# A change to a kernel

A Trainium2 kernel in Tile. Each change is traced through the code before it is run; then its result is given, and at the end why.

## The inputs

From the reference program:

~~~python
D_MODEL = 1024
BATCH = 1
SEQ = 256
DEPTH = 2
HEAD_DIM = 64
ROPE_DIM = HEAD_DIM // 4
ROPE_THETA = 500000.0
Q_BLOCK = 128
LN_EPS = 1e-5
DIFF_HEADS = 4
NSA_HEADS = 8
NSA_KV_HEADS = 2
NSA_CMP_LEN = 32
NSA_CMP_STRIDE = 16
NSA_CMP_HIDDEN = 256
NSA_SEL_LEN = 64
NSA_TOPK = 8
NSA_WINDOW = 512
NSA_Q_BLOCK = 64
NSA_N_BRANCH = 3
NSA_BIG = 1e4
NEG = -1e30
FOX_HEADS = D_MODEL // HEAD_DIM
FOX_WIDTH = FOX_HEADS * HEAD_DIM
D_FF = 4 * D_MODEL
ALPHA = (2 * DEPTH) ** 0.25
BETA = (8 * DEPTH) ** -0.25
N_EVEN = (DEPTH + 1) // 2
N_ODD = DEPTH // 2
DIFF_QK = DIFF_HEADS * 2 * HEAD_DIM
DIFF_V = DIFF_HEADS * 2 * HEAD_DIM
NSA_Q = NSA_HEADS * HEAD_DIM
NSA_KV = NSA_KV_HEADS * HEAD_DIM
EVEN_SPLITS = (DIFF_QK, DIFF_QK, DIFF_V, NSA_Q, NSA_KV, NSA_KV, NSA_KV, NSA_KV, NSA_KV, NSA_KV, NSA_HEADS * NSA_N_BRANCH)
EVEN_COLS = sum(EVEN_SPLITS)
EVEN_MIX = DIFF_V + NSA_Q
ODD_SPLITS = (FOX_WIDTH, FOX_WIDTH, FOX_WIDTH, FOX_HEADS)
ODD_COLS = sum(ODD_SPLITS)
DEPTH_2 = 1
def setup_inputs(seed=0):
    out = dict(first_inputs(seed))
    for name, value in second_inputs(seed + 1).items():
        if name != "x":
            out[name + "_2"] = value
    return out
def setup_inputs(seed=0):
    import zlib
    import numpy as np
    out = dict(_drawn_inputs(seed))
    spreads = {}
    factors = {'diff_subln': 3.785,
     'nsa_pe': 3.171,
     'nsa_cmp_b1': 5.353,
     'norm1_g_2': 2.817,
     'attn_sink_2': 64.0}
    for name, (base, spread) in spreads.items():
        noise = np.random.default_rng([zlib.crc32(name.encode()), seed]).standard_normal(out[name].shape)
        drawn = base * np.exp(spread * noise) if base else spread * noise
        out[name] = __import__('jax').numpy.asarray(drawn.astype(out[name].dtype))
    for name, factor in factors.items():
        out[name] = (out[name] * factor).astype(out[name].dtype)
    return out
~~~

## The kernel

This version passes the check below. Parts that the changes do not touch are left out, as marked.

~~~python
import math
from contextlib import ExitStack
import numpy as np
import concourse.bass as bass
import concourse.tile as tile
from concourse import mybir
from concourse._compat import with_exitstack
F32 = mybir.dt.float32
F32R = mybir.dt.float32r
BF16 = mybir.dt.bfloat16
I32 = mybir.dt.int32
AF = mybir.ActivationFunctionType
ALU = mybir.AluOpType
AX = mybir.AxisListType
P = 128
S = 256
D = 1024
ALPHA = 4.0 ** 0.25
NEG = -1e30
NE = 64
def constants():
    c = {}
# ... lines 23 to 33 left out
    col = np.tile(np.arange(64), 4).astype(np.float32)
# ... lines 35 to 47 left out
    U = (np.arange(S)[:, None] <= np.arange(S)[None]).astype(np.float32)
# ... lines 49 to 63 left out
def tile_net(ctx: ExitStack, tc: tile.TileContext, a, out, dbg=None):
    nc = tc.nc
    te, ve, se, ge, sy = nc.tensor, nc.vector, nc.scalar, nc.gpsimd, nc.sync
    x_in = a["x"][0]
    def dump(name, ap):
        if dbg and name in dbg:
            sy.dma_start(dbg[name], ap)
    def bc(ap, *shape):
        return ap.to_broadcast(list(shape))
    cp = ctx.enter_context(tc.tile_pool(name="cp", bufs=1))
    PSUM = bass.MemoryType.PSUM
    pmm = ctx.enter_context(tc.tile_pool(name="pmm", bufs=2, space=PSUM))
    ptp = ctx.enter_context(tc.tile_pool(name="ptp", bufs=2, space=PSUM))
    sm = ctx.enter_context(tc.tile_pool(name="sm", bufs=4))
    xp = ctx.enter_context(tc.tile_pool(name="xp", bufs=2))
    cur = {}
    def ps(tag):
        pool = {"mm": pmm, "tp": ptp}.get(tag) or cur[tag]
        return pool.tile([P, 512], F32, tag=tag, name="ps_" + tag)
    class psum_phase:
        def __init__(self, **tags):
            self.tags = tags
        def __enter__(self):
            self.es = ExitStack()
            cur.clear()
            for t, n in self.tags.items():
                cur[t] = self.es.enter_context(tc.tile_pool(name="p" + t, bufs=n, space=PSUM))
        def __exit__(self, *e):
            self.es.close()
    ident = cp.tile([P, P], F32, name="ident")
    ge.memset(ident, 0.0)
    ge.affine_select(out=ident, in_=ident, compare_op=ALU.not_equal, fill=1.0, base=0,
                     pattern=[[-1, P]], channel_multiplier=1)
    identb = cp.tile([P, P], BF16, name="identb")
    ve.tensor_copy(identb, ident)
    eps5 = cp.tile([P, 2], F32, name="eps5")
    ve.memset(eps5[:, 0:1], 1e-5)
    ve.memset(eps5[:, 1:2], 1e-6)
    x = xp.tile([P, 2, D], F32, tag="x", name="x0")
    for tb in range(2):
        sy.dma_start(x[:, tb], x_in[tb * P:(tb + 1) * P, :])
    def const(name, shape, src=None):
        t = cp.tile(shape, F32, name="c_" + name)
        sy.dma_start(t, a[name] if src is None else src)
        return t
# ... lines 109 to 113 left out
    maskb = cp.tile([P, 2, P], BF16, name="maskb")
    ve.tensor_copy(maskb, masks)
    dense = ctx.enter_context(ExitStack())
    xtp = dense.enter_context(tc.tile_pool(name="xtp", bufs=1))
    raw = dense.enter_context(tc.tile_pool(name="raw", bufs=5))
    hlp = dense.enter_context(tc.tile_pool(name="hlp", bufs=4))
    def load(src, k, n):
        t = raw.tile([P, k, n], F32, tag="raw", name="raw")
        sy.dma_start(t, src)
        return t
    def split(v, k, n):
        h = hlp.tile([P, k, n], F32R, tag="wh", name="wh")
        l = hlp.tile([P, k, n], F32R, tag="wl", name="wl")
        se.activation(h, v, AF.Copy)
        ve.tensor_tensor(l, v, h.bitcast(F32), op=ALU.subtract)
        return h, l
    def mm3(o, xh, xl, wh, wl, start, stop):
        te.matmul(o, xh, wh, start=start, stop=False, skip_group_check=True)
        te.matmul(o, xl, wh, start=False, stop=False, skip_group_check=True)
        te.matmul(o, xh, wl, start=False, stop=stop, skip_group_check=True)
# ... lines 134 to 146 left out
    def split_T(xx, xh, xl):
        for tb in range(2):
            for q in range(2):
                b = ps("tp")
                for j in range(4):
                    te.transpose(b[:, j * P:(j + 1) * P], xx[:, tb, (4 * q + j) * P:(4 * q + j + 1) * P], ident)
                hv = xh[:, 4 * q:4 * q + 4, tb * P:(tb + 1) * P]
                bv = b.rearrange("p (j t) -> p j t", j=4)
                se.activation(hv, bv, AF.Copy)
                ve.tensor_tensor(xl[:, 4 * q:4 * q + 4, tb * P:(tb + 1) * P], bv, hv.bitcast(F32), op=ALU.subtract)
    def xT_tiles():
        xh = xtp.tile([P, 8, S], F32R, tag="xh", name="xh")
        xl = xtp.tile([P, 8, S], F32R, tag="xl", name="xl")
        return xh, xl
    lns = ctx.enter_context(ExitStack())
    lnp = lns.enter_context(tc.tile_pool(name="lnp", bufs=1))
    def load_ln(layer, i):
        g = lnp.tile([P, D], F32, tag="lng", name="lng")
        b = lnp.tile([P, D], F32, tag="lnb", name="lnb")
        sy.dma_start(g, bc(a["ln_gain"][layer, i:i + 1, :], P, D))
        sy.dma_start(b, bc(a["ln_bias"][layer, i:i + 1, :], P, D))
        return g, b
    def ln(acc, xx, gb):
        g, b = gb
        y = xp.tile([P, 2, D], F32, tag="x", name="xn")
        for tb in range(2):
            st = sm.tile([P, 2, 6], F32, tag="st", name="st")
# ... lines 174 to 177 left out
            mv = sm.tile([P, 4], F32, tag="mv", name="mv")
# ... lines 179 to 185 left out
    def mlp(xh, xl, wup, wdn, mp):
        acc = [[ps("acc") for _ in range(2)] for _ in range(2)]
        def up(c):
# ... lines 189 to 202 left out
            hh = mp.tile([P, 4, S], F32R, tag="hh", name="hh")
            hl = mp.tile([P, 4, S], F32R, tag="hl", name="hl")
            for i in range(2):
                rr = mp.tile([P, 512], F32, tag="rr", name="rr")
                sq = mp.tile([P, 512], F32, tag="sq", name="sq")
# ... lines 208 to 212 left out
            return hh, hl
        def down(c, hh, hl):
            for r in range(2):
                r0 = c * 512 + r * 256
                t = load(wdn[r0:r0 + 256, :].rearrange("(k p) f -> p k f", p=P), 2, D)
                for k in range(2):
                    fb = 2 * r + k
                    wh, wl = split(t[:, k, :].rearrange("p (a b) -> p a b", a=2), 2, 512)
                    for tb in range(2):
                        s = slice(tb * P, tb * P + P)
                        for hf in range(2):
                            mm3(acc[tb][hf], hh[:, fb, s], hl[:, fb, s], wh[:, hf, :], wl[:, hf, :],
                                c == 0 and fb == 0, c == 7 and fb == 3)
# ... lines 226 to 232 left out
        return acc
    def out_part(mh, ml, w, hf, r, pt, first, last):
        t = load(w[r * 512:(r + 1) * 512, hf * 512:(hf + 1) * 512].rearrange("(k p) f -> p k f", p=P), 4, 512)
        for h2 in range(2):
            wh, wl = split(t[:, 2 * h2:2 * h2 + 2, :], 2, 512)
            for k in range(2):
                kt = 4 * r + 2 * h2 + k
                for tb in range(2):
                    s = slice(tb * P, tb * P + P)
                    mm3(pt[tb], mh[:, kt, s], ml[:, kt, s], wh[:, k, :], wl[:, k, :],
                        first and h2 == 0 and k == 0, last and h2 == 1 and k == 1)
    def rope16(v, H, tb, ap):
        t = ap.tile([P, 8, 16], F32, tag="ropet", name="ropet")
        r = rope[:, tb]
        ge.tensor_tensor(t[:, :H, 0:8], v[:, :, 8:16], bc(r[:, None, 16:24], P, H, 8), op=ALU.mult)
        ge.tensor_tensor(t[:, :H, 8:16], v[:, :, 0:8], bc(r[:, None, 24:32], P, H, 8), op=ALU.mult)
        ge.tensor_tensor(v[:, :, 0:16], v[:, :, 0:16], bc(r[:, None, 0:16], P, H, 16), op=ALU.mult)
        ge.tensor_tensor(v[:, :, 0:16], v[:, :, 0:16], t[:, :H, :], op=ALU.add)
    def to_T(dst, src, n, tb, eng):
        b = ps("tp")
        for j in range(n):
            te.transpose(b[:, j * P:(j + 1) * P], src[:, j * P:(j + 1) * P], ident)
        bv = b[:, :n * P].rearrange("p (j t) -> p j t", j=n)
        o = dst[:, :, tb * P:(tb + 1) * P]
        if eng is se:
            se.copy(o, bv)
        else:
            ve.tensor_copy(o, bv)
    def scores(q, k0, k1, ap, extra=None):
        pt = ap.tile([P, 2, 384], F32, tag="pt", name="pt")
        l = sm.tile([P, 2, 2], F32, tag="l", name="l")
        m = sm.tile([P, 2, 4], F32, tag="m", name="m")
# ... lines 265 to 281 left out
    def p_T(pv, ap, eng):
        b = ps("tp")
        for j in range(3):
            te.transpose(b[:, j * P:(j + 1) * P], pv[:, j * P:(j + 1) * P], ident)
        t = ap.tile([P, 384], F32, tag="pT", name="pT")
        if eng is se:
            se.copy(t, b[:, :384])
        else:
            ve.tensor_copy(t, b[:, :384])
        return t
    def hl_evac(b, mh, ml):
        se.activation(mh, b, AF.Copy)
        ve.tensor_tensor(ml, b, mh.bitcast(F32), op=ALU.subtract)
    def pv_pair(b, pts, v, start):
        for tb in range(2):
            for h in range(2):
                o = b[h * 64:h * 64 + 64, tb * P:S]
                te.matmul(o, v(h, tb), pts[h][:, tb * S:tb * S + S - tb * P], start=start and tb == 0, stop=False,
                          skip_group_check=True)
    xh, xl = xT_tiles()
    split_T(x, xh, xl)
    W = a["w_in_even"][0]
    def mix_tiles(mixp):
        return (mixp.tile([P, 8, S], F32R, tag="mh", name="mh"), mixp.tile([P, 8, S], F32R, tag="ml", name="ml"))
    with ExitStack() as es:
        mh, ml = mix_tiles(es.enter_context(tc.tile_pool(name="mix0", bufs=1)))
        ap = es.enter_context(tc.tile_pool(name="at0", bufs=2))
        a1 = es.enter_context(tc.tile_pool(name="at0s", bufs=1))
        gb = load_ln(0, 0)
        pe_sb = a1.tile([32, P], F32, name="pe_sb")
        sy.dma_start(pe_sb, a["nsa_pe"][0].rearrange("j (a b) d -> (j a) (b d)", b=2))
        b1_sb = a1.tile([64, 256], F32, name="b1_sb")
        for j in range(2):
            sy.dma_start(b1_sb[32 * j:32 * j + 32, :], bc(a["nsa_cmp_b1"][0, j:j + 1, :], 32, 256))
        w2_sb = a1.tile([P, 2, 2, 64], F32, name="w2_sb")
        sy.dma_start(w2_sb, a["nsa_cmp_w2"][0].rearrange("j (k p) d -> p j k d", p=P))
        lp = a1.tile([P, 256], F32, name="lp")
        sy.dma_start(lp, bc(a["diff_lambda"][0:1].rearrange("o a b -> o (a b)"), P, 256))
        g08 = a1.tile([P, P], F32, name="g08")
        sy.dma_start(g08, bc(a["diff_subln"][0:1, :], P, P))
        ve.tensor_scalar(g08, g08, 0.8, None, op0=ALU.mult)
        lt = sm.tile([P, 2, 64], F32, tag="lt", name="lt", bufs=1)
        lpv = lp.rearrange("p (a b c) -> p a b c", a=2, b=2)
        ve.tensor_mul(lt, lpv[:, :, 0, :], lpv[:, :, 1, :])
        ls = sm.tile([P, 4], F32, tag="ls", name="ls", bufs=1)
# ... lines 327 to 330 left out
        peT = a1.tile([P, 2, 16], F32, name="peT")
# ... lines 332 to 340 left out
        for br in ("s", "w"):
            kT[br] = a1.tile([P, 2, S], F32, name="kT" + br)
            v_sb[br] = a1.tile([P, 2, P], F32, name="v" + br)
        def kv_branch(br, psrc, tb):
            kd = ap.tile([P, 2, 2, 64], F32, tag="kd", name="kd")
            ve.tensor_copy(kd, bc(psrc[:, 0:128].rearrange("p (g d) -> p g d", g=2)[:, :, None, :], P, 2, 2, 64))
            rope16(kd.rearrange("p g e d -> p (g e) d"), 4, tb, ap)
            se.copy(v_sb[br][:, tb, :], psrc[:, 128:256])
            to_T(kT[br], kd.rearrange("p g e d -> p (g e d)"), 2, tb, ve)
        CT = [a1.tile([P, 16, 2, 16], F32, name=f"CT{j}") for j in range(2)]
        ptc = [ps("s") for _ in range(2)]
        for tb in range(2):
            h = ap.tile([P, 4, 2, 64], F32, tag="hc", name="hc")
# ... lines 354 to 370 left out
        gate = a1.tile([P, 2, 24], F32, name="gate")
        for tb in range(2):
            kv_branch("w", c2[tb][:, 0:256], tb)
            se.activation(gate[:, tb], c2[tb][:, 256:280], AF.Exp, scale=-1.0)
        ve.tensor_scalar(gate, gate, 1.0, None, op0=ALU.add)
        ve.reciprocal(gate, gate)
        gv = gate.rearrange("p t (h b) -> p t h b", b=3)
        def qk_chunk(c0, scale, name):
            pt = proj(xh, xl, W, c0, 512)
            T = a1.tile([P, 4, S], F32, name=name)
            for tb in range(2):
                h = ap.tile([P, 8, 64], F32, tag="hq", name="hq")
                se.activation(h.rearrange("p h d -> p (h d)"), pt[tb], AF.Copy, scale=scale)
                rope16(h, 8, tb, ap)
                to_T(T, h.rearrange("p h d -> p (h d)"), 4, tb, ve)
            return T
# ... lines 387 to 394 left out
        hid = a1.tile([64, 256], F32, name="hid")
# ... lines 396 to 400 left out
        hidT = a1.tile([P, 2, 32], F32, name="hidT")
        hidR = a1.tile([P, 2, 2, 4, 16], F32, name="hidR")
        bv = b[:, :128].rearrange("p (k j m) -> p k j m", k=2, j=2)
# ... lines 404 to 413 left out
        vblk = a1.tile([P, 8, 64], F32, name="vblk")
        ve.tensor_tensor(vblk, bc(b2[:, None, 0:64], P, 8, 64), bc(blk[:, :, None], P, 8, 64), op=ALU.mult)
        kcs = a1.tile([32, 2, 64], F32, name="kcs")
        ve.tensor_copy(kcs, bc(b[:32, None, 0:64], 32, 2, 64))
        kct = a1.tile([32, 2, 16], F32, name="kct")
# ... lines 419 to 424 left out
        kcT = a1.tile([P, 32], F32, name="kcT")
        ve.tensor_copy(kcT, b[:, 0:32])
        pcT = a1.tile([P, S], F32, name="pcT")
        for tb in range(2):
# ... lines 429 to 433 left out
            sc = ap.tile([P, 8, 16], F32, tag="scm", name="scm")
            r = sm.tile([P, 2, 8], F32, tag="scr", name="scr")
# ... lines 436 to 448 left out
        def nsa_pair(p):
# ... lines 450 to 453 left out
            for bi, br in ((1, "s"), (2, "w")):
                pt, l = scores(qnT[:, p], kT[br][:, g], kT[br][:, g], ap)
                f = sm.tile([P, 2, 2], F32, tag="f", name="f")
# ... lines 457 to 465 left out
        def diff_head(h, ob, va):
            pt, l = scores(qaT[:, h], kaT[:, h], kaT[:, h], ap)
            f = sm.tile([P, 2, 2], F32, tag="f", name="f")
# ... lines 469 to 483 left out
        va = a1.tile([P, 2, 512], F32, name="va")
        for tb in range(2):
# ... lines 486 to 493 left out
        acc0 = [ps("mm"), ps("mm")]
        out_part(mh, ml, wo, 0, 1, acc0, True, False)
        for qb in range(2):
            sq = ap.tile([P, 512], F32, tag="osq", name="osq")
            se.activation(sq, ob[qb], AF.Square)
            r = sm.tile([P, 4], F32, tag="orr", name="orr")
# ... lines 500 to 502 left out
            on = ap.tile([P, 512], F32, tag="on", name="on")
# ... lines 504 to 512 left out
        if dbg and "mix0" in dbg:
            mt = a1.tile([P, 8, S], F32, name="mt")
            ve.tensor_add(mt, mh.bitcast(F32), ml.bitcast(F32))
            dump("mix0", mt)
        with psum_phase(acc=2):
            out_part(mh, ml, wo, 0, 0, acc0, False, True)
            acc1 = [ps("acc"), ps("acc")]
# ... lines 520 to 525 left out
    def mlp_layer(layer, x):
        gb = load_ln(layer, 1)
        xh, xl = xT_tiles()
        split_T(x, xh, xl)
        with tc.tile_pool(name="mp", bufs=2) as mp, psum_phase(acc=4):
            acc = mlp(xh, xl, a["mlp_w_up"][layer], a["mlp_w_down"][layer], mp)
            return ln(acc, x, gb)
    x = mlp_layer(0, x)
    dump("x2", x)
    if dbg and "stop2" in dbg:
        return
    bp = ctx.enter_context(tc.tile_pool(name="bp", bufs=1, side="right"))
    identr = bp.tile([P, P], F32R, name="identr")
    ve.tensor_copy(identr, ident)
    kTa = bp.tile([P, 2, 512], F32, name="kTa")
    vall = bp.tile([P, 4, P], F32, name="vall")
    nsink = bp.tile([P, 8], F32, name="nsink")
    sy.dma_start(nsink, bc(a["attn_sink_2"][0:1, :], P, 8))
    ve.tensor_scalar(nsink, nsink, -1.0, None, op0=ALU.mult)
    modrow = [bp.tile([P, 512], F32, name=f"mod{g}") for g in range(3)]
    sT = bp.tile([P, 8, 32], F32, name="sT")
    cs = bp.tile([16, 3, P], F32, name="cs")
# ... lines 548 to 557 left out
    def ada(g, wp):
        bt = wp.tile([P, 512], F32, tag="adab", name="adab")
# ... lines 560 to 564 left out
        for kt in range(8):
            t = wp.tile([P, 2048], F32, tag="adaw", name="adaw", bufs=2)
# ... lines 567 to 570 left out
        ve.tensor_tensor(modrow[g], b, bt, op=ALU.add)
    def mod_bcast(which, src, wp):
        g, i0 = which // 2, (which % 2) * 2
        h = wp.tile([P, 512], F32R, tag="mbh", name="mbh")
        l = wp.tile([P, 512], F32R, tag="mbl", name="mbl")
        se.activation(h, modrow[g], AF.Copy)
        ve.tensor_tensor(l, modrow[g], h.bitcast(F32), op=ALU.subtract)
        out = []
        for i in range(2):
            r = 32 * (i0 + i) + src
            e = bc(identr[:, r:r + 1], P, P)
            b = ps("tp")
            te.matmul(b, e, h, start=True, stop=False)
            te.matmul(b, e, l, start=False, stop=True)
            out.append(b)
        return out
    def mod_affine(isc, ish, src, gname, wp):
        A = wp.tile([P, D], F32, tag=f"A{src}", name="A")
        B = wp.tile([P, D], F32, tag=f"B{src}", name="B")
        sy.dma_start(A, bc(a[gname][0:1, :], P, D))
        for i, b in enumerate(mod_bcast(isc, src, wp)):
            s = slice(i * 512, (i + 1) * 512)
            ve.scalar_tensor_tensor(A[:, s], b, 1.0, A[:, s], op0=ALU.add, op1=ALU.mult)
        for i, b in enumerate(mod_bcast(ish, src, wp)):
            se.copy(B[:, i * 512:(i + 1) * 512], b)
        return A, B
    def rms_mod(xx, A, B, hx, wp):
        for tb in range(2):
            scr = wp.tile([P, D], F32, tag="rscr", name="rscr")
            r = sm.tile([P, 2], F32, tag="rms", name="rms")
            se.activation(scr, xx[:, tb], AF.Square, accum_out=r[:, 0:1])
            se.activation(r[:, 0:1], r[:, 0:1], AF.Sqrt, bias=eps5[:, 1:2], scale=1.0 / D)
            ve.reciprocal(r[:, 1:2], r[:, 0:1])
            ve.scalar_tensor_tensor(hx[:, tb], xx[:, tb], r[:, 1:2], A, op0=ALU.mult, op1=ALU.mult)
            ve.tensor_add(hx[:, tb], hx[:, tb], B)
    Wi = a["w_in_2"][0]
    def kv2(pt, slot, rope_fn, wp):
        for tb in range(2):
            kd = wp.tile([P, 2, 2, 64], F32, tag="kd", name="kd")
            ve.tensor_copy(kd, bc(pt[tb][:, 0:128].rearrange("p (g d) -> p g d", g=2)[:, :, None, :], P, 2, 2, 64))
            if rope_fn:
                rope_fn(kd.rearrange("p g e d -> p (g e) d"), 4, tb)
            se.copy(vall[:, 2 * slot + tb, :], pt[tb][:, 128:256])
            to_T(kTa[:, :, slot * S:(slot + 1) * S], kd.rearrange("p g e d -> p (g e d)"), 2, tb, ve)
    with tc.tile_pool(name="cx", bufs=1) as wp, psum_phase(acc=4):
        ada(0, wp)
        A, B = mod_affine(1, 0, 1, "norm1_g_2", wp)
        cx = wp.tile([P, 2, D], F32, name="cx")
        for tb in range(2):
# ... lines 620 to 626 left out
    W = a["w_in_odd"][0]
    with ExitStack() as es:
        mh, ml = mix_tiles(es.enter_context(tc.tile_pool(name="mix1", bufs=1)))
        ap = es.enter_context(tc.tile_pool(name="at1", bufs=2))
        a1 = es.enter_context(tc.tile_pool(name="at1s", bufs=1))
        gb = load_ln(1, 0)
        wf = a1.tile([P, 8, 16], F32, name="wf")
        sy.dma_start(wf, W[:, 3072:3088].rearrange("(k p) f -> p k f", p=P))
        wfh = a1.tile([P, 8, 16], F32R, name="wfh")
        wfl = a1.tile([P, 8, 16], F32R, name="wfl")
        se.activation(wfh, wf, AF.Copy)
        ve.tensor_tensor(wfl, wf, wfh.bitcast(F32), op=ALU.subtract)
        fb = a1.tile([P, 16], F32, name="fb")
        sy.dma_start(fb, bc(a["fox_f_bias"][0:1, :], P, 16))
        cum = a1.tile([P, 2, S], F32, name="cum")
# ... lines 642 to 650 left out
        z = a1.tile([P, 6, 32], F32, name="z")
# ... lines 652 to 666 left out
        for tb in range(2):
            te.matmul(cq[:16, :S], z[:, 5, tb * 16:tb * 16 + 16], cum[:, tb, :], start=tb == 0, stop=tb == 1)
        zero = a1.tile([P, S], F32, name="zero")
        ge.memset(zero, 0.0)
        CK = a1.tile([P, S], F32R, name="CK")
# ... lines 672 to 674 left out
        E = a1.tile([P, 16], F32R, name="E")
        ve.tensor_tensor(E, ident[:, 0:16], ident[:, 32:48], op=ALU.add)
        va = a1.tile([P, 2, D], F32, name="fva")
        fqT = [a1.tile([P, 4, S], F32, name=f"fq{i}") for i in range(2)]
        fkT = [a1.tile([P, 4, S], F32, name=f"fk{i}") for i in range(2)]
        for half in range(2):
            for T, c0, sc_ in ((fqT, 0, 0.125), (fkT, 1024, 1.0)):
                pt = proj(xh, xl, W, c0 + half * 512, 512)
                for tb in range(2):
                    h = ap.tile([P, 512], F32, tag="hq", name="hq")
# ... lines 685 to 689 left out
            for p4 in range(4):
                p = half * 4 + p4
                def extra(b, h):
                    e = bc(E[:, 2 * p + h:2 * p + h + 1], P, P)
                    te.matmul(b[:, 0:P], e, CK[:, 0:P], start=False, stop=False, skip_group_check=True)
                    te.matmul(b[:, P:384], e, CK, start=False, stop=False, skip_group_check=True)
                pt, l = scores(fqT[half][:, p4], fkT[half][:, p4], fkT[half][:, p4], ap, extra)
                f = sm.tile([P, 2, 2], F32, tag="f", name="f")
# ... lines 698 to 707 left out
        acc0 = [ps("mm"), ps("mm")]
        out_part(mh, ml, wo, 0, 0, acc0, True, False)
        pa.__exit__()
        with psum_phase(acc=2):
            out_part(mh, ml, wo, 0, 1, acc0, False, True)
            acc1 = [ps("acc"), ps("acc")]
# ... lines 714 to 717 left out
    with tc.tile_pool(name="ad", bufs=1) as wp:
# ... lines 719 to 725 left out
    with tc.tile_pool(name="hx", bufs=1) as wp:
        A, B = mod_affine(1, 0, 0, "norm1_g_2", wp)
        hx = wp.tile([P, 2, D], F32, name="hx")
# ... lines 729 to 731 left out
    with ExitStack() as es:
        mh, ml = mix_tiles(es.enter_context(tc.tile_pool(name="mix2", bufs=1)))
        ap = es.enter_context(tc.tile_pool(name="at2", bufs=2))
        a1 = es.enter_context(tc.tile_pool(name="at2s", bufs=1))
        pa = psum_phase(s=3, o=1)
        pa.__enter__()
        ropex = a1.tile([P, 2, 64], F32, name="ropex")
        sy.dma_start(ropex, a["ropex"])
        band = a1.tile([P, 2, 4 * S], F32, name="band")
        sy.dma_start(band, a["band"])
        rcnt = a1.tile([P, 4, S], F32, name="rcnt")
        sy.dma_start(rcnt.rearrange("p g t -> p (g t)"), bc(a["rcnt"], P, 4 * S))
        pw = a1.tile([P, 4, P], F32, name="pw")
        sy.dma_start(pw, a["pool_w_2"][0].rearrange("g c d -> c g d"))
        psc = a1.tile([4, P], F32, name="psc")
        sy.dma_start(psc, a["pool_scale_2"][0].rearrange("(g p) -> g p", p=P))
        psT = a1.tile([P, 4], F32, name="psT")
# ... lines 749 to 751 left out
        def ropex_fn(v, H, tb):
# ... lines 753 to 757 left out
            t = ap.tile([P, 2, 8, 2, 16], F32, tag="rx", name="rx")
# ... lines 759 to 765 left out
        qT = a1.tile([P, 4, S], F32, name="qT")
        pt = proj(xh, xl, Wi, 0, 512)
        for tb in range(2):
            h = ap.tile([P, 8, 64], F32, tag="hq", name="hq")
# ... lines 770 to 772 left out
        for p in range(4):
            g = p // 2
            PT = [ap.tile([P, 4, S], F32, tag=f"PT{h}", name="PT") for h in range(2)]
            for qb in range(2):
                bs = [ps("s"), ps("s")]
                m = sm.tile([P, 2], F32, tag="m2", name="m2")
                l = sm.tile([P, 3, 2], F32, tag="l2", name="l2")
                pt = ap.tile([P, 2, 512], F32, tag="pt", name="pt")
# ... lines 781 to 812 left out
        psb = a1.tile([P, 2, 512], F32, name="psb")
        pt = proj(xh, xl, Wi, 768, 512)
        for tb in range(2):
            se.copy(psb[:, tb], pt[tb])
        for g in range(4):
# ... lines 818 to 820 left out
            d = ap.tile([P, S], F32, tag="pd", name="pd")
# ... lines 822 to 827 left out
        wo = a["w_out_2"][0]
        acc0 = [ps("mm"), ps("mm")]
        out_part(mh, ml, wo, 0, 1, acc0, True, False)
        pa.__exit__()
        with psum_phase(acc=2), tc.tile_pool(name="g1p", bufs=1) as gp:
            out_part(mh, ml, wo, 0, 0, acc0, False, True)
            acc1 = [ps("acc"), ps("acc")]
            out_part(mh, ml, wo, 1, 1, acc1, True, False)
            out_part(mh, ml, wo, 1, 0, acc1, False, True)
            G1 = gp.tile([P, D], F32, name="G1")
            for i, b in enumerate(mod_bcast(2, 0, gp)):
                se.copy(G1[:, i * 512:(i + 1) * 512], b)
            x5 = xp.tile([P, 2, D], F32, tag="x", name="x5")
            for tb in range(2):
                for hf in range(2):
                    s = slice(hf * 512, (hf + 1) * 512)
                    ve.tensor_tensor(x5[:, tb, s], (acc0, acc1)[hf][tb], G1[:, s], op=ALU.mult)
                    ve.tensor_add(x5[:, tb, s], x5[:, tb, s], x[:, tb, s])
        x = x5
    moe = ctx.enter_context(ExitStack())
    mo1 = moe.enter_context(tc.tile_pool(name="mo1", bufs=1, side="right"))
    xgh = mo1.tile([P, 2, 8, P], F32R, name="xgh")
    xgl = mo1.tile([P, 2, 8, P], F32R, name="xgl")
    Rr = mo1.tile([P, 2, S], F32R, name="Rr")
    posm = mo1.tile([P, 2, NE], F32, name="posm")
    cnt = mo1.tile([1, 32], I32, name="cnt")
    iota = mo1.tile([P, 4, NE], F32, name="iota")
    ge.iota(iota, pattern=[[NE, 4], [1, NE]], base=0, channel_multiplier=0, allow_small_or_imprecise_dtypes=True)
    G2 = mo1.tile([P, D], F32, name="G2")
    acc_p = moe.enter_context(tc.tile_pool(name="pacc", bufs=4, space=PSUM))
    acc = [[acc_p.tile([P, 512], F32, tag="acc", name="acc") for _ in range(2)] for _ in range(2)]
    with ExitStack() as es:
        a1 = es.enter_context(tc.tile_pool(name="rt", bufs=1))
        A, B = mod_affine(4, 3, 0, "norm2_g_2", a1)
        for i, b in enumerate(mod_bcast(5, 0, a1)):
            se.copy(G2[:, i * 512:(i + 1) * 512], b)
        hx = a1.tile([P, 2, D], F32, name="hx2")
# ... lines 865 to 868 left out
        for tb in range(2):
# ... lines 870 to 872 left out
        wr = a1.tile([P, 8, NE], F32, name="wr")
        sy.dma_start(wr, a["w_router_2"][0].rearrange("(k p) e -> p k e", p=P))
        rb = a1.tile([P, NE], F32, name="rb")
        sy.dma_start(rb, bc(a["router_bias_2"][0:1, :], P, NE))
        wrh = a1.tile([P, 8, NE], F32R, name="wrh")
        wrl = a1.tile([P, 8, NE], F32R, name="wrl")
        se.activation(wrh, wr, AF.Copy)
        ve.tensor_tensor(wrl, wr, wrh.bitcast(F32), op=ALU.subtract)
# ... lines 881 to 886 left out
        sc = a1.tile([P, 2, NE], F32, name="rsc")
        se.activation(sc, lg[:, 0:128].rearrange("p (t e) -> p t e", t=2), AF.Sigmoid)
        bi = a1.tile([P, 2, NE], F32, name="rbi")
        ve.tensor_tensor(bi, sc, bc(rb[:, None, :], P, 2, NE), op=ALU.add)
        bg = bi.rearrange("p t (g e) -> p (t g) e", e=8)
        m = a1.tile([P, 4, 16], F32, name="rm")
        eq = a1.tile([P, 16, 8], F32, name="req")
# ... lines 894 to 901 left out
        gs = a1.tile([P, 2, 16], F32, name="rgs")
# ... lines 903 to 905 left out
        v8 = a1.tile([P, 2, 8], F32, name="rv8")
        gr = a1.tile([P, 2, 16], F32, name="rgr")
        mask = a1.tile([P, 2, NE], F32, name="rmask")
        for tb in range(2):
# ... lines 910 to 915 left out
        for tb in range(2):
            ve.max(out=v8[:, tb], in_=bi[:, tb])
            ve.match_replace(out=mask[:, tb], in_to_replace=v8[:, tb], in_values=bi[:, tb], imm_value=1e30)
        ve.tensor_scalar(mask, mask, 1e30, None, op0=ALU.is_equal)
        gt = a1.tile([P, 2, NE], F32, name="rgt")
        rs = a1.tile([P, 2], F32, name="rrs")
        ve.tensor_tensor(gt, sc, mask, op=ALU.mult)
        ve.tensor_reduce(rs, gt, axis=AX.X, op=ALU.add)
        ve.reciprocal(rs, rs)
        for tb in range(2):
# ... lines 926 to 929 left out
        mkb = a1.tile([P, 2, NE], BF16, name="mkb")
        ve.tensor_copy(mkb, mask)
        tri = a1.tile([P, P], BF16, name="tri")
        ones = a1.tile([P, P], BF16, name="ones")
        ge.memset(ones, 1.0)
        ge.affine_select(out=tri, in_=ones, compare_op=ALU.is_gt, fill=0.0, base=0, pattern=[[1, P]],
                         channel_multiplier=-1)
# ... lines 937 to 943 left out
        ve.tensor_scalar(posm, posm, 1.0, None, op0=ALU.subtract)
        cf = a1.tile([1, 32], F32, name="cf")
        ve.tensor_reduce(cf, pq[:1, 128:192].rearrange("p (a b) -> p a b", b=2), axis=AX.X, op=ALU.max)
        ve.tensor_copy(cnt, cf)
        ap = es.enter_context(tc.tile_pool(name="shp", bufs=2))
# ... lines 949 to 958 left out
        hsh = a1.tile([P, 2, S], F32R, name="hsh")
        hsl = a1.tile([P, 2, S], F32R, name="hsl")
        for tb in range(2):
            sg = ap.tile([P, S], F32, tag="ssg", name="ssg")
# ... lines 963 to 969 left out
        for k in range(2):
            wh, wl = split(t[:, k, :].rearrange("p (a b) -> p a b", a=2), 2, 512)
            for tb in range(2):
                s = slice(tb * P, tb * P + P)
                for hf in range(2):
                    mm3(acc[tb][hf], hsh[:, k, s], hsl[:, k, s], wh[:, hf, :], wl[:, hf, :], k == 0, False)
    dense.close()
    wes = ctx.enter_context(ExitStack())
    wp = wes.enter_context(tc.tile_pool(name="wp", bufs=4))
    mp = wes.enter_context(tc.tile_pool(name="mop", bufs=2))
    def expert_w(e):
        w = wp.tile([P, 2, 8, S], F32, tag="wgu", name="wgu")
        sy.dma_start(w[:, 0], a["w_gate_2"][0, e].rearrange("(p j) f -> p j f", j=8))
        sy.dma_start(w[:, 1], a["w_up_2"][0, e].rearrange("(p j) f -> p j f", j=8))
        d = wp.tile([P, 2, D], F32, tag="wd", name="wd")
        sy.dma_start(d, a["w_down_2"][0, e].rearrange("(p j) f -> p j f", j=2))
        return w, d
    def select(e0, n, r):
        sel = mp.tile([P, 2, n, NE], F32R, tag=f"sel{n}", name="sel", bufs=n // 2)
        for tb in range(2):
            ve.tensor_tensor(sel[:, tb, :n], bc(iota[:, r, None, :], P, n, NE),
                             bc(posm[:, tb, e0:e0 + n, None], P, n, NE), op=ALU.is_equal)
        return sel
    def gather(sel, n):
        xe = mp.tile([P, 8, n * NE], F32, tag=f"xe{n}", name="xe", bufs=n // 2)
        N = n * NE
        for j2 in range(4):
            b = ps("tp")
            for j in range(2):
                o = b[:, j * S:j * S + N]
                for tb in range(2):
                    rhs = sel[:, tb, :n].rearrange("p e s -> p (e s)")
                    te.matmul(o, xgh[:, tb, 2 * j2 + j, :], rhs, start=tb == 0, stop=False)
                    te.matmul(o, xgl[:, tb, 2 * j2 + j, :], rhs, start=False, stop=tb == 1)
            bv = b.rearrange("p (j n) -> p j n", j=2)[:, :, :N]
            if j2 % 2:
                se.copy(xe[:, 2 * j2:2 * j2 + 2, :N], bv)
            else:
                ve.tensor_copy(xe[:, 2 * j2:2 * j2 + 2, :N], bv)
        return xe
    def pair(e0, sel, xe, q, W):
        b = ps("tp")
        for tb in range(2):
            te.matmul(b[:, tb * S:(tb + 1) * S], sel[:, tb, 2 * q:2 * q + 2].rearrange("p e s -> p (e s)"), Rr[:, tb, :],
                      start=True, stop=True)
        bv = b.rearrange("p (t n) -> p t n", t=2)
        sT_ = mp.tile([P, 2, P], F32R, tag="selT", name="selT")
        se.activation(sT_, bv[:, :, 0:P], AF.Copy)
        gsl = mp.tile([P, 1], F32, tag="gsl", name="gsl")
        for h in range(2):
            hs = slice(64 * h, 64 * h + 64)
            gvw = bv[hs, :, P:S].rearrange("p t (l e) -> p t l e", l=2)[:, :, :, e0 + h]
            ve.tensor_reduce(gsl[hs], gvw, axis=AX.XY, op=ALU.add)
        gu = ps("mm")
        for j in range(8):
            for h in range(2):
                te.matmul(gu[64 * h:64 * h + 64, :], xe[:, j, (2 * q + h) * NE:(2 * q + h + 1) * NE], W[h][0][:, :, j, :],
                          start=j == 0, stop=j == 7, skip_group_check=True)
        sg = mp.tile([P, S], F32, tag="sg", name="sg")
        se.activation(sg, gu[:, 0:S], AF.Silu)
        hh = mp.tile([P, 2, P], F32, tag="hh2", name="hh2")
        ve.tensor_tensor(hh.rearrange("p j q -> p q j"), sg.rearrange("p (q j) -> p q j", j=2),
                         gu[:, S:512].rearrange("p (q j) -> p q j", j=2), op=ALU.mult)
        b = ps("tp")
        for j in range(2):
            te.transpose(b[:, j * P:(j + 1) * P], hh[:, j, :], ident)
        hT = mp.tile([P, 2, P], F32, tag="hT2", name="hT2")
        se.copy(hT, b[:, 0:S].rearrange("p (j n) -> p j n", j=2))
        for hf in range(2):
            y = ps("mm")
            for j in range(2):
                for h in range(2):
                    te.matmul(y[64 * h:64 * h + 64, :], hT[:, j, 64 * h:64 * h + 64],
                              W[h][1][:, j, hf * 512:(hf + 1) * 512], start=j == 0, stop=j == 1, skip_group_check=True)
            yh = mp.tile([P, 512], F32R, tag="yh", name="yh")
            yl = mp.tile([P, 512], F32R, tag="yl", name="yl")
            se.activation(yh, y, AF.Copy, scale=gsl)
            ve.scalar_tensor_tensor(yl, y, gsl, yh.bitcast(F32), op0=ALU.mult, op1=ALU.subtract)
            for tb in range(2):
                te.matmul(acc[tb][hf], sT_[:, tb, :], yh, start=False, stop=False, skip_group_check=True)
                te.matmul(acc[tb][hf], sT_[:, tb, :], yl, start=False, stop=True, skip_group_check=True)
    for quad in range(NE // 4):
        sel = select(4 * quad, 4, 0)
        xe = gather(sel, 4)
        for q in range(2):
            e0 = 4 * quad + 2 * q
            Wt = [expert_w(e0), expert_w(e0 + 1)]
            pair(e0, sel, xe, q, Wt)
            tc.no_sync_barrier()
            nv = nc.values_load(cnt[0:1, e0 // 2:e0 // 2 + 1], min_val=0, max_val=256)
            def more(r):
                if r == 4:
                    return
                with tc.If(nv > 64 * r):
                    s2 = select(e0, 2, r)
                    pair(e0, s2, gather(s2, 2), 0, Wt)
                    more(r + 1)
            more(1)
            tc.no_sync_barrier()
    wes.close()
    fin = moe.enter_context(tc.tile_pool(name="fin", bufs=2))
    fg = fin.tile([P, D], F32, tag="fg", name="fg", bufs=1)
    sy.dma_start(fg, bc(a["final_g_2"][None, :], P, D))
    for tb in range(2):
        y = fin.tile([P, D], F32, tag="fy", name="fy")
        r = sm.tile([P, 2], F32, tag="rms", name="rms")
        for hf in range(2):
            s = slice(hf * 512, (hf + 1) * 512)
            ve.tensor_tensor(y[:, s], acc[tb][hf], G2[:, s], op=ALU.mult)
            ve.tensor_add(y[:, s], y[:, s], x[:, tb, s])
        scr = fin.tile([P, D], F32, tag="fs", name="fs")
        se.activation(scr, y, AF.Square, accum_out=r[:, 0:1])
# ... lines 1082 to 1085 left out
_INS = ['x', 'ln_gain', 'ln_bias', 'mlp_w_up', 'mlp_w_down', 'w_in_even', 'w_out_even', 'diff_lambda', 'diff_subln',
# ... lines 1087 to 1090 left out
_OUTS = [((1, 256, 1024), 'float32')]
def kernel(**inputs):
# ... lines 1093 to 1100 left out
    for name, a in data.items():
        arrays[f"in_{name}_dram"] = a
        args[name] = nc.dram_tensor(f"in_{name}_dram", a.shape, _mybir.dt.from_np(a.dtype), kind="ExternalInput").ap()
    outs = []
    for i, (shape, dtype) in enumerate(_OUTS):
        dt = _mybir.dt.from_np(np.dtype(dtype))
        outs.append(nc.dram_tensor(f"out_{i}_dram", shape, dt, kind="ExternalOutput").ap())
# ... lines 1108 to 1112 left out
~~~

## The check

Each version is built for the chip and then run in the instruction-level simulator with its race detector on. The run must end, and the outputs must be finite and agree with the reference within bounds. A version can fail by a data race, a semaphore race, a deadlock, NaN or inf, wrong values, a read of memory that it has not written, or a refusal by the build. The simulator fills memory that was never written with NaN and refuses most reads of bytes that still belong to an earlier tile. Tile gives a tile its slot at its first write; tiles of one tag take their slots in the order in which the code first writes them, while other ready work may be reordered; a deadlock over slots is found when the kernel is built.

## Change 1, to the kernel above

~~~diff
--- before.py
+++ after.py
@@ -115,8 +115,8 @@
     ve.tensor_copy(maskb, masks)
     dense = ctx.enter_context(ExitStack())
     xtp = dense.enter_context(tc.tile_pool(name="xtp", bufs=1))
-    raw = dense.enter_context(tc.tile_pool(name="raw", bufs=5))
-    hlp = dense.enter_context(tc.tile_pool(name="hlp", bufs=4))
+    raw = dense.enter_context(tc.tile_pool(name="raw", bufs=4))
+    hlp = dense.enter_context(tc.tile_pool(name="hlp", bufs=3))
     def load(src, k, n):
         t = raw.tile([P, k, n], F32, tag="raw", name="raw")
         sy.dma_start(t, src)
@@ -534,7 +534,17 @@
     dump("x2", x)
     if dbg and "stop2" in dbg:
         return
-    bp = ctx.enter_context(tc.tile_pool(name="bp", bufs=1, side="right"))
+    mo1 = ctx.enter_context(tc.tile_pool(name="mo1", bufs=1, side="right"))
+    xgh = mo1.tile([P, 2, 8, P], F32R, name="xgh")
+    xgl = mo1.tile([P, 2, 8, P], F32R, name="xgl")
+    Rr = mo1.tile([P, 2, S], F32R, name="Rr")
+    posm = mo1.tile([P, 2, NE], F32, name="posm")
+    cnt = mo1.tile([1, 32], I32, name="cnt")
+    iota = mo1.tile([P, 5, NE], F32, name="iota")
+    ge.iota(iota, pattern=[[NE, 5], [1, NE]], base=0, channel_multiplier=0, allow_small_or_imprecise_dtypes=True)
+    Gm = mo1.tile([P, D], F32, name="Gm")
+    bps = ctx.enter_context(ExitStack())
+    bp = bps.enter_context(tc.tile_pool(name="bp", bufs=1, side="right"))
     identr = bp.tile([P, P], F32R, name="identr")
     ve.tensor_copy(identr, ident)
     kTa = bp.tile([P, 2, 512], F32, name="kTa")
@@ -569,10 +579,10 @@
                 te.matmul(b[32 * i:32 * i + 32, :], sT[:, kt, :], t[:, i * 512:(i + 1) * 512], start=kt == 0,
                           stop=kt == 7, skip_group_check=True)
         ve.tensor_tensor(modrow[g], b, bt, op=ALU.add)
-    def mod_bcast(which, src, wp):
+    def mod_bcast(which, src):
         g, i0 = which // 2, (which % 2) * 2
-        h = wp.tile([P, 512], F32R, tag="mbh", name="mbh")
-        l = wp.tile([P, 512], F32R, tag="mbl", name="mbl")
+        h = xgh[:, 0, 0:4].rearrange("p a b -> p (a b)")
+        l = xgl[:, 0, 0:4].rearrange("p a b -> p (a b)")
         se.activation(h, modrow[g], AF.Copy)
         ve.tensor_tensor(l, modrow[g], h.bitcast(F32), op=ALU.subtract)
         out = []
@@ -588,10 +598,10 @@
         A = wp.tile([P, D], F32, tag=f"A{src}", name="A")
         B = wp.tile([P, D], F32, tag=f"B{src}", name="B")
         sy.dma_start(A, bc(a[gname][0:1, :], P, D))
-        for i, b in enumerate(mod_bcast(isc, src, wp)):
+        for i, b in enumerate(mod_bcast(isc, src)):
             s = slice(i * 512, (i + 1) * 512)
             ve.scalar_tensor_tensor(A[:, s], b, 1.0, A[:, s], op0=ALU.add, op1=ALU.mult)
-        for i, b in enumerate(mod_bcast(ish, src, wp)):
+        for i, b in enumerate(mod_bcast(ish, src)):
             se.copy(B[:, i * 512:(i + 1) * 512], b)
         return A, B
     def rms_mod(xx, A, B, hx, wp):
@@ -829,38 +839,28 @@
         acc0 = [ps("mm"), ps("mm")]
         out_part(mh, ml, wo, 0, 1, acc0, True, False)
         pa.__exit__()
-        with psum_phase(acc=2), tc.tile_pool(name="g1p", bufs=1) as gp:
+        with psum_phase(acc=2):
             out_part(mh, ml, wo, 0, 0, acc0, False, True)
             acc1 = [ps("acc"), ps("acc")]
             out_part(mh, ml, wo, 1, 1, acc1, True, False)
             out_part(mh, ml, wo, 1, 0, acc1, False, True)
-            G1 = gp.tile([P, D], F32, name="G1")
-            for i, b in enumerate(mod_bcast(2, 0, gp)):
-                se.copy(G1[:, i * 512:(i + 1) * 512], b)
+            for i, b in enumerate(mod_bcast(2, 0)):
+                se.copy(Gm[:, i * 512:(i + 1) * 512], b)
             x5 = xp.tile([P, 2, D], F32, tag="x", name="x5")
             for tb in range(2):
                 for hf in range(2):
                     s = slice(hf * 512, (hf + 1) * 512)
-                    ve.tensor_tensor(x5[:, tb, s], (acc0, acc1)[hf][tb], G1[:, s], op=ALU.mult)
+                    ve.tensor_tensor(x5[:, tb, s], (acc0, acc1)[hf][tb], Gm[:, s], op=ALU.mult)
                     ve.tensor_add(x5[:, tb, s], x5[:, tb, s], x[:, tb, s])
         x = x5
     moe = ctx.enter_context(ExitStack())
-    mo1 = moe.enter_context(tc.tile_pool(name="mo1", bufs=1, side="right"))
-    xgh = mo1.tile([P, 2, 8, P], F32R, name="xgh")
-    xgl = mo1.tile([P, 2, 8, P], F32R, name="xgl")
-    Rr = mo1.tile([P, 2, S], F32R, name="Rr")
-    posm = mo1.tile([P, 2, NE], F32, name="posm")
-    cnt = mo1.tile([1, 32], I32, name="cnt")
-    iota = mo1.tile([P, 4, NE], F32, name="iota")
-    ge.iota(iota, pattern=[[NE, 4], [1, NE]], base=0, channel_multiplier=0, allow_small_or_imprecise_dtypes=True)
-    G2 = mo1.tile([P, D], F32, name="G2")
     acc_p = moe.enter_context(tc.tile_pool(name="pacc", bufs=4, space=PSUM))
     acc = [[acc_p.tile([P, 512], F32, tag="acc", name="acc") for _ in range(2)] for _ in range(2)]
     with ExitStack() as es:
         a1 = es.enter_context(tc.tile_pool(name="rt", bufs=1))
         A, B = mod_affine(4, 3, 0, "norm2_g_2", a1)
-        for i, b in enumerate(mod_bcast(5, 0, a1)):
-            se.copy(G2[:, i * 512:(i + 1) * 512], b)
+        for i, b in enumerate(mod_bcast(5, 0)):
+            se.copy(Gm[:, i * 512:(i + 1) * 512], b)
         hx = a1.tile([P, 2, D], F32, name="hx2")
         rms_mod(x, A, B, hx, a1)
         dump("hx2", hx)
@@ -974,8 +974,10 @@
                 for hf in range(2):
                     mm3(acc[tb][hf], hsh[:, k, s], hsl[:, k, s], wh[:, hf, :], wl[:, hf, :], k == 0, False)
     dense.close()
+    bps.close()
+    NB = 4
     wes = ctx.enter_context(ExitStack())
-    wp = wes.enter_context(tc.tile_pool(name="wp", bufs=4))
+    wp = wes.enter_context(tc.tile_pool(name="wp", bufs=NB))
     mp = wes.enter_context(tc.tile_pool(name="mop", bufs=2))
     def expert_w(e):
         w = wp.tile([P, 2, 8, S], F32, tag="wgu", name="wgu")
@@ -984,38 +986,44 @@
         d = wp.tile([P, 2, D], F32, tag="wd", name="wd")
         sy.dma_start(d, a["w_down_2"][0, e].rearrange("(p j) f -> p j f", j=2))
         return w, d
-    def select(e0, n, r):
-        sel = mp.tile([P, 2, n, NE], F32R, tag=f"sel{n}", name="sel", bufs=n // 2)
-        for tb in range(2):
-            ve.tensor_tensor(sel[:, tb, :n], bc(iota[:, r, None, :], P, n, NE),
-                             bc(posm[:, tb, e0:e0 + n, None], P, n, NE), op=ALU.is_equal)
+    def select(e0):
+        sel = mp.tile([P, 2, 4, NE], F32R, tag="sel", name="sel")
+        for tb in range(2):
+            ve.tensor_tensor(sel[:, tb], bc(iota[:, 0, None, :], P, 4, NE),
+                             bc(posm[:, tb, e0:e0 + 4, None], P, 4, NE), op=ALU.is_equal)
         return sel
-    def gather(sel, n):
-        xe = mp.tile([P, 8, n * NE], F32, tag=f"xe{n}", name="xe", bufs=n // 2)
-        N = n * NE
+    def select2(e0, r, sfx=""):
+        sel = mp.tile([P, 2, 4, NE], F32R, tag="sel" + sfx, name="selo", bufs=1 if sfx else 2)
+        for tb in range(2):
+            for i in range(2):
+                ve.tensor_tensor(sel[:, tb, 2 * i:2 * i + 2], bc(iota[:, r + i, None, :], P, 2, NE),
+                                 bc(posm[:, tb, e0:e0 + 2, None], P, 2, NE), op=ALU.is_equal)
+        return sel
+    def gather(sel, n, sfx=""):
+        xe = mp.tile([P, 8, n * NE], F32, tag="xe" + sfx, name="xe", bufs=1 if sfx else 2)
         for j2 in range(4):
             b = ps("tp")
             for j in range(2):
-                o = b[:, j * S:j * S + N]
+                o = b[:, j * S:(j + 1) * S]
                 for tb in range(2):
-                    rhs = sel[:, tb, :n].rearrange("p e s -> p (e s)")
+                    rhs = sel[:, tb].rearrange("p e s -> p (e s)")
                     te.matmul(o, xgh[:, tb, 2 * j2 + j, :], rhs, start=tb == 0, stop=False)
                     te.matmul(o, xgl[:, tb, 2 * j2 + j, :], rhs, start=False, stop=tb == 1)
-            bv = b.rearrange("p (j n) -> p j n", j=2)[:, :, :N]
+            bv = b.rearrange("p (j n) -> p j n", j=2)
             if j2 % 2:
-                se.copy(xe[:, 2 * j2:2 * j2 + 2, :N], bv)
+                se.copy(xe[:, 2 * j2:2 * j2 + 2], bv)
             else:
-                ve.tensor_copy(xe[:, 2 * j2:2 * j2 + 2, :N], bv)
+                ve.tensor_copy(xe[:, 2 * j2:2 * j2 + 2], bv)
         return xe
-    def pair(e0, sel, xe, q, W):
+    def stage_a(e0, sel, xe, q, W, sfx=""):
         b = ps("tp")
         for tb in range(2):
             te.matmul(b[:, tb * S:(tb + 1) * S], sel[:, tb, 2 * q:2 * q + 2].rearrange("p e s -> p (e s)"), Rr[:, tb, :],
                       start=True, stop=True)
         bv = b.rearrange("p (t n) -> p t n", t=2)
-        sT_ = mp.tile([P, 2, P], F32R, tag="selT", name="selT")
+        sT_ = mp.tile([P, 2, P], F32R, tag="selT" + sfx, name="selT", bufs=1 if sfx else 2)
         se.activation(sT_, bv[:, :, 0:P], AF.Copy)
-        gsl = mp.tile([P, 1], F32, tag="gsl", name="gsl")
+        gsl = mp.tile([P, 1], F32, tag="gsl" + sfx, name="gsl")
         for h in range(2):
             hs = slice(64 * h, 64 * h + 64)
             gvw = bv[hs, :, P:S].rearrange("p t (l e) -> p t l e", l=2)[:, :, :, e0 + h]
@@ -1025,15 +1033,17 @@
             for h in range(2):
                 te.matmul(gu[64 * h:64 * h + 64, :], xe[:, j, (2 * q + h) * NE:(2 * q + h + 1) * NE], W[h][0][:, :, j, :],
                           start=j == 0, stop=j == 7, skip_group_check=True)
-        sg = mp.tile([P, S], F32, tag="sg", name="sg")
+        sg = mp.tile([P, S], F32, tag="sg", name="sg", bufs=1)
         se.activation(sg, gu[:, 0:S], AF.Silu)
-        hh = mp.tile([P, 2, P], F32, tag="hh2", name="hh2")
+        hh = mp.tile([P, 2, P], F32, tag="hh2" + sfx, name="hh2", bufs=1 if sfx else 2)
         ve.tensor_tensor(hh.rearrange("p j q -> p q j"), sg.rearrange("p (q j) -> p q j", j=2),
                          gu[:, S:512].rearrange("p (q j) -> p q j", j=2), op=ALU.mult)
+        return sT_, gsl, hh
+    def stage_b(sT_, gsl, hh, W, sfx=""):
         b = ps("tp")
         for j in range(2):
             te.transpose(b[:, j * P:(j + 1) * P], hh[:, j, :], ident)
-        hT = mp.tile([P, 2, P], F32, tag="hT2", name="hT2")
+        hT = mp.tile([P, 2, P], F32, tag="hT2", name="hT2", bufs=1)
         se.copy(hT, b[:, 0:S].rearrange("p (j n) -> p j n", j=2))
         for hf in range(2):
             y = ps("mm")
@@ -1048,24 +1058,46 @@
             for tb in range(2):
                 te.matmul(acc[tb][hf], sT_[:, tb, :], yh, start=False, stop=False, skip_group_check=True)
                 te.matmul(acc[tb][hf], sT_[:, tb, :], yl, start=False, stop=True, skip_group_check=True)
-    for quad in range(NE // 4):
-        sel = select(4 * quad, 4, 0)
-        xe = gather(sel, 4)
-        for q in range(2):
-            e0 = 4 * quad + 2 * q
-            Wt = [expert_w(e0), expert_w(e0 + 1)]
-            pair(e0, sel, xe, q, Wt)
-            tc.no_sync_barrier()
-            nv = nc.values_load(cnt[0:1, e0 // 2:e0 // 2 + 1], min_val=0, max_val=256)
-            def more(r):
-                if r == 4:
-                    return
-                with tc.If(nv > 64 * r):
-                    s2 = select(e0, 2, r)
-                    pair(e0, s2, gather(s2, 2), 0, Wt)
-                    more(r + 1)
-            more(1)
-            tc.no_sync_barrier()
+    NP = NE // 2
+    W = {}
+    def load_w(e):
+        if e < NE:
+            W.setdefault(e // 2, []).append(expert_w(e))
+    def overflow(n, nv):
+        e0 = 2 * n
+        with tc.If(nv > 64):
+            sel = select2(e0, 1, "o")
+            xe = gather(sel, 4, "o")
+            st = stage_a(e0, sel, xe, 0, W[n], "o")
+            stage_b(*st, W[n], "o")
+            with tc.If(nv > 128):
+                st = stage_a(e0, sel, xe, 1, W[n], "o")
+                stage_b(*st, W[n], "o")
+            with tc.If(nv > 192):
+                sel = select2(e0, 3, "o")
+                xe = gather(sel, 4, "o")
+                st = stage_a(e0, sel, xe, 0, W[n], "o")
+                stage_b(*st, W[n], "o")
+    for e in range(NB):
+        load_w(e)
+    sels = {0: select(0)}
+    xes = {0: gather(sels[0], 4)}
+    st = stage_a(0, sels[0], xes[0], 0, W[0])
+    for n in range(NP):
+        stage_b(*st, W[n])
+        if n + 1 < NP:
+            q = (n + 1) // 2
+            st = stage_a(2 * n + 2, sels[q], xes[q], (n + 1) % 2, W[n + 1])
+        if n % 2 == 0 and n + 2 < NP:
+            q = n // 2 + 1
+            sels[q] = select(4 * q)
+            xes[q] = gather(sels[q], 4)
+        tc.no_sync_barrier()
+        nv = nc.values_load(cnt[0:1, n:n + 1], min_val=0, max_val=256)
+        overflow(n, nv)
+        tc.no_sync_barrier()
+        load_w(2 * n + NB)
+        load_w(2 * n + 1 + NB)
     wes.close()
     fin = moe.enter_context(tc.tile_pool(name="fin", bufs=2))
     fg = fin.tile([P, D], F32, tag="fg", name="fg", bufs=1)
@@ -1075,7 +1107,7 @@
         r = sm.tile([P, 2], F32, tag="rms", name="rms")
         for hf in range(2):
             s = slice(hf * 512, (hf + 1) * 512)
-            ve.tensor_tensor(y[:, s], acc[tb][hf], G2[:, s], op=ALU.mult)
+            ve.tensor_tensor(y[:, s], acc[tb][hf], Gm[:, s], op=ALU.mult)
             ve.tensor_add(y[:, s], y[:, s], x[:, tb, s])
         scr = fin.tile([P, D], F32, tag="fs", name="fs")
         se.activation(scr, y, AF.Square, accum_out=r[:, 0:1])
~~~

### Trace

1. The hunks, in the diff's order.
 - `raw` goes from 5 to 4 buffers and `hlp` from 4 to 3.
 - `mo1` (right side) now opens before `bp`; `iota` grows to 5 rows; `Gm` replaces `G1` and `G2`; `bp` moves into its own stack `bps`.
 - `mod_bcast` takes its `h` and `l` from `xgh` and `xgl` instead of tags `mbh` and `mbl`.
 - Pool `g1p` goes, and the old `mo1` block goes.
 - `bps.close()` follows `dense.close()`; `wp` keeps 4 buffers as `NB`.
 - `select`, `select2` and `gather` work on four 64-wide groups, with "o"-suffixed tags for overflow.
 - `pair` splits into `stage_a` and `stage_b`; `sg` and `hT2` drop to one buffer.
 - The expert loop is pipelined over 32 pairs, with `overflow` in `If` blocks. The final multiply reads `Gm`.

2. `raw` and `hlp` slots. `load` writes one `raw` tile, and in the printed callers `split` calls read it. `split` makes one `wh` and one `wl`, which `mm3` consumes before a third later split needs the slot. In `down` and `out_part`, at most one pair per split is held while being used. Does any caller hold more than three? The printed callers hold one; the inside of `proj` is left out, and the lines of `up` in `mlp` are left out, so neither is guessed at.

3. Space, at2 phase. `raw` slot: 2·1024·4 = 8192 B. `wh`+`wl`: 8192 B. Saved: 8192 + 8192. `g1p` held `G1` 4096, `mbh` 2048, `mbl` 2048, so 8192 more at the old peak. Saved in all: 24576 B. New `mo1`: 8192·2 + 2048 + 512 + cnt (at most 128) + 1280 + 4096 = 24448 B. The peak with at2 open is therefore 128 B below the passing peak, so whatever the left-out constants in `cp` take, this phase fits. Before the `g1p` point, at2 is larger than it used to be, but never above that peak.

4. Space, at1 phase. Here growth is 24448 − 16384 = 8064 B. Compared with at2: at1s holds wf, wfh, wfl 1536, fb 64, cum 2048, z 768, zero and CK 2048, E 64, fva 8192, fq and fk 16384, about 31.1 KB. The at2s tiles total about 23.6 KB (ropex 512, band 8192, rcnt 4096, pw 2048, psc 512, qT 4096, psb 4096, psT). The double-buffered pool: at1 has hq 2048, pt 3072, pT 1536, doubled to 13312. At2 has rx 2048, hq 2048, kd 1024, PT 8192, pt 4096, pd 1024, doubled to 36864. At1 also has `lnp`, 8192 at most more. The difference is 8192 + 7500 − 23552, about −7.9 KB. At1 sits below a peak that was already accepted. Listed sums for at1 come to about 204 KB of the roughly 208 KiB (212992 B) usable that the Trainium skill's SBUF page gives.

5. Space, the rest. cx: A and B 8192, cx 8192, rscr 4096, adaw 16384, adab and small tiles; about 40 KB on a base of about 144 KB, so under. rt: `mo1` and `bp` both existed there before, so it shrinks. Experts: `wp` 4·24576 = 98304. `mop`: sel 4096, selo 2048, xe 16384, xeo 8192, selT 3072, sg 1024, hh2 3072, hT2 1024, yh/yl 8192, gsl small: about 47 KB. With `xp`, `cp`, `sm` at 22 KB and `mo1` at 24 KB the total is about 192 KB. Fits.

6. Pool order. Right side: `mo1`, then `bp`; `bps.close()` takes off the top one. After it, are `identr`, `modrow`, `kTa`, `vall` or `sT` read? The expert code reads `ident` from `cp`, and `Rr`, `posm`, `cnt`, `iota`, `xgh`, `xgl` from `mo1`; the final multiply reads `Gm`. The last `mod_bcast` is the one with index 5, inside `rt`. Closed.

7. `mod_bcast` scratch. `h = xgh[:, 0, 0:4].rearrange("p a b -> p (a b)")` is 4·128 = 512 contiguous fp32, matching `modrow[g]` and the 512-column matmul. The second call rewrites `h` while the first call's matmuls may be pending; Tile records WAR on the same tile, and the order is drawn. Could it destroy gathered data? All calls (cx, hx, index 2, index 4/3, index 5) come before `hx2` is made, and the real contents of `xgh` derive from hx2 in later lines. After the fill, `xgh` is read by `gather`. The fill lines are partly left out, but the hunk leaves them unchanged. Two `tp` banks are returned, and both are read before the next call. Closed.

8. `Gm`. It is written by `se.copy` for index 2, read for `x5`, rewritten for index 5, and read at the end. The rewrite waits on the x5 reads through tile dependencies, and `mo1` outlives `fin`. Closed.

9. Overflow arithmetic. `select2(e0, 1)` fills groups 0–1 with iota row 1 (64..127) and 2–3 with row 2 (128..191). `stage_a` with q=0 reads groups 0,1 and q=1 reads groups 2,3, both with gates `e0 + h`. The second `select2(e0, 3)` uses rows 3 and 4; row 4 exists because `iota` has 5 rows, and its half is never used since only q=0 follows. Counts of at most 256 need rows 0..3. Conditions 64, 128, 192 match. Closed.

10. Main loop. n=0: `stage_b` on W[0]; `stage_a(2, sels[0], xes[0], 1, W[1])`, experts 2,3 in groups 2,3; `select(4)` into sels[1]; overflow(0); loads of experts 4, 5. n=1: `stage_a(4, sels[1], …, 0, W[2])`, with W[2] loaded in the previous trip. n=2: stage_a(6, sels[1], …, 1, W[3]), then select(8) takes the slot of sels[0], whose last reader was in n=0. n=30: stage_a(62, sels[15], …, 1, W[31]); `n + 2 < 32` is false; load_w(64) does nothing. n=31: stage_b and overflow only. W[31] was loaded at n=29. Every index is written first.

11. Slots. `wgu`/`wd`: four live; loads of 2n+4 and 2n+5 come after overflow(n), the last reader of W[n], so no cycle. `selT`, `gsl`, `hh2`: one set for n+1 is live across the `If`, two slots; overflow uses "o" tags, so it neither waits for nor overwrites that set. `sg` (one) is freed by the `hh` product in the same stage; `hT2` (one) by the y matmuls. The shared `tp` and `mm` banks of stage_a(n+1) are read out before the barrier. `selo` with one slot: is it rewritten in `If(nv > 192)` while a reader remains? Its last readers are the q=1 matmuls in the preceding sibling `If`, earlier in program order; `xeo` likewise. No later instruction is needed to free any slot. Closed.

12. PSUM. `pmm` 2, `ptp` 2, `pacc` 4: eight banks. `acc` was started with `k == 0` by the shared expert, and every added matmul has `start=False`. The PSUM page says a `first_mm` clears only its own bank and quadrants; the `gu` and `y` starts lie in other banks, and their halves at partitions 0 and 64 are in different quadrants. The stages of the pairs merely interleave differently.

13. Operands. `gather` writes b[:, 0:256] and b[:, 256:512], one bank in all; `xe` slices are [P,2,256] on both sides. PSUM is read only by ScalarE and VectorE, and `ge.iota` writes SBUF. The `W = {}` rebinding affects only `qk_chunk`, which has already run; the stages take their own `W`.

14. Weighing. No fault was found. The riskiest access is the scratch use of `xgh`/`xgl` by `mod_bcast`, closed by the index-5 call standing before `hx2` and its gather operands. Next is the one-slot `selo` in sibling `If` blocks, closed by program order of its readers. A pass is expected; the residual risk is space in partly unseen phases.

Verdict before the run: it passes the check (chance of passing: 87 in 100).

### Result

The version passed the check.

## Why change 1 passed

A near version deadlocked:

~~~text
DeadlockException: Deadlock detected!
Tile selo_7986 (needed by I-7985, BassTileConditionalBlock from kernel.py::1068) is waiting for a slot of tag 'sel' of pool 'mop' (bufs=2); only 1 of that tag's slots is held (by sel_7926), but this control-flow block can't start until as many are free as its body uses.
If the tiles on a line above must be live at the same time, raise bufs= for their tag or give some of them another tag.
  line 1140, in kernel: with _tile.TileContext(nc) as tc:
~~~

From that version to this one:

~~~diff
--- before.py
+++ after.py
@@ -976,5 +976,5 @@
     dense.close()
     bps.close()
-    NB = 5
+    NB = 4
     wes = ctx.enter_context(ExitStack())
     wp = wes.enter_context(tc.tile_pool(name="wp", bufs=NB))
@@ -993,6 +993,6 @@
                              bc(posm[:, tb, e0:e0 + 4, None], P, 4, NE), op=ALU.is_equal)
         return sel
-    def select2(e0, r):
-        sel = mp.tile([P, 2, 4, NE], F32R, tag="sel", name="selo")
+    def select2(e0, r, sfx=""):
+        sel = mp.tile([P, 2, 4, NE], F32R, tag="sel" + sfx, name="selo", bufs=1 if sfx else 2)
         for tb in range(2):
             for i in range(2):
@@ -1000,6 +1000,6 @@
                                  bc(posm[:, tb, e0:e0 + 2, None], P, 2, NE), op=ALU.is_equal)
         return sel
-    def gather(sel, n):
-        xe = mp.tile([P, 8, n * NE], F32, tag="xe", name="xe")
+    def gather(sel, n, sfx=""):
+        xe = mp.tile([P, 8, n * NE], F32, tag="xe" + sfx, name="xe", bufs=1 if sfx else 2)
         for j2 in range(4):
             b = ps("tp")
@@ -1067,6 +1067,6 @@
         e0 = 2 * n
         with tc.If(nv > 64):
-            sel = select2(e0, 1)
-            xe = gather(sel, 4)
+            sel = select2(e0, 1, "o")
+            xe = gather(sel, 4, "o")
             st = stage_a(e0, sel, xe, 0, W[n], "o")
             stage_b(*st, W[n], "o")
@@ -1075,6 +1075,6 @@
                 stage_b(*st, W[n], "o")
             with tc.If(nv > 192):
-                sel = select2(e0, 3)
-                xe = gather(sel, 4)
+                sel = select2(e0, 3, "o")
+                xe = gather(sel, 4, "o")
                 st = stage_a(e0, sel, xe, 0, W[n], "o")
                 stage_b(*st, W[n], "o")
~~~

The place most likely to break is the `If` of `overflow(n, nv)`, because the pipelined loop keeps tiles live across it. At n=0, `select(4)` and `gather` fill `sels[1]` and `xes[1]` before the block, while a later reader of both, `stage_a` for experts 4 and 5, comes in trip 1, after it.

The near version took `selo` from tag `sel` (`bufs=2`). Its body makes two such tiles, `select2(e0, 1)` and `select2(e0, 3)`. The message reports one slot held, by `sel_7926`, likely the look-ahead selection, and states the rule: the block "can't start until as many are free as its body uses". The holder's reader stands behind the block, so neither moves. `gather` shared tag `xe` in the same way. The message does not name it, and a version with only that sharing was not run.

Here `"sel" + sfx` and `"xe" + sfx` give the body its own tags with `bufs=1`. No tile outside holds them, and the second `selo` and `xe` reuse the slot once earlier readers in the same body are done. `selT`, `gsl` and `hh2` also carry `sfx`, so the set made for pair n+1 holds no slot that the body needs. `sg`, `hT2`, `yh` and `yl` stay shared, but their readers all precede the block.

The deciding rule comes from the message. The pass is a simulator result only.

On a chip. No chip run of this version is shown, and a pass in the simulator leaves that open.

The trace in hindsight. The forecast was right. Step 11 came nearest: one stage set stays live across the `If`, and "overflow uses "o" tags". It also tested the reuse of the single `selo` slot between sibling blocks. It did not say that `sels` and `xes` are held across the block too, nor why sharing tag `sel` would stop the build; step 10 has the trips that show this.

The sums of 24576, 24448, 8064, 98304 and about 47 KB recount correctly. Step 2 left the insides of `proj` and `up` open, and steps 4 and 5 rested on partly unseen `cp` and `sm` sizes. The pass settles that space and slots sufficed, and that the `xgh` scratch use in step 7 gave right values in the simulator.

To carry over. When a loop is pipelined so that tiles made before a control-flow block are read only after it, count for each tag the slots held across the block and those the body uses. If a tag has at least one slot held for tiles whose readers must stay behind the block, and those held and those the body uses together exceed `bufs`, the block cannot start, so raise `bufs=` or check that the body's tiles have tags of their own.
